# FFN gate/up phase: a second Strassen–Winograd level for the S4·B22 products of paired column blocks, with scratch moved into `um` and a small `t2` pool

A Trainium2 kernel in Tile, reviewed for correctness before it was run.

## The reference

~~~python
import math
import jax, jax.numpy as jnp
from jax import lax
import numpy as np
D_MODEL = 1024
BATCH = 1
SEQ = 1024
DEPTH = 1
CHUNK = 64
N_ATTN_HEADS = 8
HEAD_DIM = 64
ATTN_WIDTH = N_ATTN_HEADS * HEAD_DIM
CONV_GROUPS = 8
CONV_WIDTH_CH = 512
CONV_K = 3
Q_BLOCK = 128
FFN_HIDDEN = int(math.ceil(8 * D_MODEL / 3 / 256) * 256)
RMS_EPS = 1e-6
_COLS = [ATTN_WIDTH, ATTN_WIDTH, ATTN_WIDTH, N_ATTN_HEADS,
         CONV_WIDTH_CH, CONV_WIDTH_CH, CONV_WIDTH_CH,
         D_MODEL, D_MODEL]
IN_COLS = sum(_COLS)
_SPLITS = list(np.cumsum(_COLS)[:-1])
kernel_name = "hybrid_shortconv_fox_sandwich_block"
def rmsnorm(x, g):
    xf = x.astype(jnp.float32)
    y = xf * lax.rsqrt(jnp.mean(xf * xf, axis=-1, keepdims=True) + RMS_EPS)
    return (y * g.astype(jnp.float32)).astype(x.dtype)
def causal_depthwise_conv(z, w):
    c = z.shape[-1]
    return lax.conv_general_dilated(
        z, w[:, None, :].astype(z.dtype), window_strides=(1,),
        padding=[(CONV_K - 1, 0)], dimension_numbers=("NWC", "WIO", "NWC"),
        feature_group_count=c)
def forgetting_attention(q, k, v, logf):
    s_len = q.shape[1]
    scale = 1.0 / math.sqrt(q.shape[-1])
    c = jnp.cumsum(logf, axis=1).transpose(0, 2, 1)
    outs = []
    for s0 in range(0, s_len, Q_BLOCK):
        s1 = s0 + Q_BLOCK
        logits = jnp.einsum("bqhd,bkhd->bhqk", q[:, s0:s1], k[:, :s1],
                            preferred_element_type=jnp.float32) * scale
        logits = logits + c[:, :, s0:s1, None] - c[:, :, None, :s1]
        qpos = jnp.arange(s0, s1)[:, None]
        kpos = jnp.arange(s1)[None, :]
        logits = jnp.where(kpos <= qpos, logits, -jnp.inf)
        p = jax.nn.softmax(logits, axis=-1)
        outs.append(jnp.einsum("bhqk,bkhd->bqhd", p.astype(v.dtype), v[:, :s1]))
    return jnp.concatenate(outs, axis=1)
def mixer(h, w_in, b_f, conv_w, w_branch, w_out):
    bsz, s_len, _ = h.shape
    proj = jnp.einsum("bsd,dn->bsn", h, w_in)
    q, k, v, f_logit, g_b, g_c, hc, gate_conv, gate_attn = jnp.split(proj, _SPLITS, axis=-1)
    ya = g_b * causal_depthwise_conv(g_c * hc, conv_w)
    shp = (bsz, s_len, N_ATTN_HEADS, HEAD_DIM)
    logf = jax.nn.log_sigmoid(f_logit.astype(jnp.float32) + b_f.astype(jnp.float32))
    yb = forgetting_attention(q.reshape(shp), k.reshape(shp), v.reshape(shp), logf)
    yb = yb.reshape(bsz, s_len, ATTN_WIDTH)
    ya_d = jnp.einsum("bsc,cd->bsd", ya, w_branch[0])
    yb_d = jnp.einsum("bsc,cd->bsd", yb, w_branch[1])
    merged = jax.nn.sigmoid(gate_conv) * ya_d + jax.nn.sigmoid(gate_attn) * yb_d
    return jnp.einsum("bsd,de->bse", merged, w_out)
def swiglu(h, w_gate_up, w_down):
    gu = jnp.einsum("bsd,df->bsf", h, w_gate_up)
    g, u = jnp.split(gu, 2, axis=-1)
    return jnp.einsum("bsf,fd->bsd", jax.nn.silu(g) * u, w_down)
def setup_inputs(seed: int = 0) -> dict:
    key = jax.random.key(seed)
    ks = jax.random.split(key, 12)
    f32 = jnp.float32
    def nrm(k, shape, fan_in):
        return jax.random.normal(k, shape, f32) * (fan_in ** -0.5)
    def gain(k):
        return 1.0 + 0.05 * jax.random.normal(k, (DEPTH, D_MODEL), f32)
    return {
        "x": jax.random.normal(ks[0], (BATCH, SEQ, D_MODEL), f32),
        "norm_mix_pre": gain(ks[1]),
        "norm_mix_post": gain(ks[2]),
        "w_in": nrm(ks[3], (DEPTH, D_MODEL, IN_COLS), D_MODEL),
        "b_f": 2.0 + 0.5 * jax.random.normal(ks[4], (DEPTH, N_ATTN_HEADS), f32),
        "conv_w": nrm(ks[5], (DEPTH, CONV_K, CONV_WIDTH_CH), CONV_K),
        "w_branch": nrm(ks[6], (DEPTH, 2, ATTN_WIDTH, D_MODEL), ATTN_WIDTH),
        "w_out": nrm(ks[7], (DEPTH, D_MODEL, D_MODEL), D_MODEL),
        "norm_ffn_pre": gain(ks[8]),
        "norm_ffn_post": gain(ks[9]),
        "w_gate_up": nrm(ks[10], (DEPTH, D_MODEL, 2 * FFN_HIDDEN), D_MODEL),
        "w_down": nrm(ks[11], (DEPTH, FFN_HIDDEN, D_MODEL), FFN_HIDDEN),
    }
def reference(x, norm_mix_pre, norm_mix_post, w_in, b_f, conv_w, w_branch, w_out,
              norm_ffn_pre, norm_ffn_post, w_gate_up, w_down):
    for l in range(DEPTH):
        h = rmsnorm(x, norm_mix_pre[l])
        m = mixer(h, w_in[l], b_f[l], conv_w[l], w_branch[l], w_out[l])
        x = x + rmsnorm(m, norm_mix_post[l])
        h = rmsnorm(x, norm_ffn_pre[l])
        f = swiglu(h, w_gate_up[l], w_down[l])
        x = x + rmsnorm(f, norm_ffn_post[l])
    return x
_drawn_inputs = setup_inputs
def setup_inputs(seed=0):
    import zlib
    import numpy as np
    out = dict(_drawn_inputs(seed))
    spreads = {}
    factors = {}
    for name, (base, spread) in spreads.items():
        noise = np.random.default_rng([zlib.crc32(name.encode()), seed]).standard_normal(out[name].shape)
        drawn = base * np.exp(spread * noise) if base else spread * noise
        out[name] = __import__('jax').numpy.asarray(drawn.astype(out[name].dtype))
    for name, factor in factors.items():
        out[name] = (out[name] * factor).astype(out[name].dtype)
    return out
~~~

## The kernel before

This version passed the check below.

Parts that the change does not touch are left out, as marked.

~~~python
from collections import defaultdict, deque
from contextlib import ExitStack
from types import SimpleNamespace
import concourse.bass as bass
import concourse.tile as tile
from concourse import mybir
from concourse.masks import make_identity, make_upper_triangular
from concourse._compat import with_exitstack
F32 = mybir.dt.float32
F32R = mybir.dt.float32r
AF = mybir.ActivationFunctionType
ALU = mybir.AluOpType
PSUM = bass.MemoryType.PSUM
DRAM = bass.MemoryType.DRAM
P = 128
S = 1024
D = 1024
KT = D // P
ST = S // P
NC = 512
H = 8
HD = 64
AW = 512
FH = 2816
NF = FH // P
NK = NF // 2
NG = (NK + 1) // 2
EPS = 1e-6
BIG = 1e30
C_Q, C_K, C_V = 0, 512, 1024
C_GB, C_GC, C_HC = 1544, 2056, 2568
C_GATE_C, C_GATE_A = 3080, 4104
VF = AW + H
HV = VF // 2
TAIL = 4
NPRE = 11
# ... lines 37 to 55 left out
):
# ... lines 57 to 59 left out
    class InOrder:
        def __init__(self, name):
            self.name, self.engine = name, getattr(bass_nc, name)
        def __getattr__(self, name):
# ... lines 64 to 79 left out
    def pool(name, bufs=1, side="left", space=None):
# ... lines 81 to 89 left out
        return stack.enter_context(tc.tile_pool(**kw)), stack.close
# ... lines 91 to 94 left out
    def sub(o, a, b):
        nc.vector.tensor_tensor(o, a, b, op=ALU.subtract)
    def mul(o, a, b):
        nc.vector.tensor_tensor(o, a, b, op=ALU.mult)
    def pinned(call, *names):
# ... lines 100 to 107 left out
    def split(hi, lo, src):
        copy(hi, src)
        sub(lo, src, f32(hi))
    def mm3(ps, a, b, start, stop, **kw):
        ah, al = a
        bh, bl = b
# ... lines 114 to 118 left out
    stat.tile([P, 56], F32, name="pad", bufs=1)
    dpool, _ = pool("dram", space=DRAM)
    c_dram = dpool.tile([H, S], F32, name="c_dram")
    v_dram = dpool.tile([S, AW], F32, name="v_dram")
    x2_dram = dpool.tile([S, D], F32, name="x2_dram")
    qk_dram = [dpool.tile([2, P, S], F32, name=f"qk_dram{j}") for j in range(4)]
    ya_dram = [dpool.tile([P, S], F32, name=f"ya_dram{m}") for m in range(4)]
    a_dram = {
        o: [dpool.tile([2, P, NC], F32, name=f"a_dram{o}{g}") for g in range(NG)]
        for o in ("A11", "A12", "A22", "S1", "S2", "S3", "S4")
    }
    pre_dram = [dpool.tile([2, P, NC], F32, name=f"pre_dram{f}") for f in range(NPRE)]
    ri_dram = [dpool.tile([2, S], F32, name=f"ri_dram{j}") for j in range(4)]
    wo_dram = dpool.tile([7, 4, P, 2, NC], F32, name="wo_dram")
    wb_dram = dpool.tile([7, 2, P, 2, NC], F32, name="wb_dram")
    sg_dram = [dpool.tile([2, P, S], F32, name=f"sg_dram{d}") for d in range(8)]
    cw = cpool.tile([P, 4, 4], F32, name="cw")[:, :3, :]
    bf = cpool.tile([P, 2 * H], F32, name="bf")[:, :H]
    ff = cpool.tile([P, ST, H], F32, name="ff")
    ident = cpool.tile([P, P], F32, name="ident")
    make_identity(bass_nc, ident)
    tri = cpool.tile([P, P], F32, name="tri")
    make_upper_triangular(bass_nc, tri)
    ones = cpool.tile([P, P], F32, name="ones")
    nc.vector.memset(ones, 1.0)
    mask = cpool.tile([P, P], F32, name="mask")
    def bcast_row(row, p, by=None, **kw):
        g = p.tile([P, row.shape[-1]], F32, **kw)
        (by or nc.sync).dma_start(g, row.partition_broadcast(P))
        return g
    def st_tile(name, w=1):
        return stat.tile([P, w], F32, tag=name, name=name)
    def rms_scale(ssq, rest=None, tile_=st_tile, w=1):
        return rms_finish(*rms_root(ssq, rest, tile_, w), tile_, w)
    def rms_root(ssq, rest=None, tile_=st_tile, w=1):
        va, sq = (tile_(n, w) for n in ("va", "sq"))
        eps = -0.5 * EPS if rest is None else rest[1]
# ... lines 156 to 173 left out
    def z_tile(name, dt=F32, w=S):
        return zp.tile([P, S], dt, tag="z", name=name, bufs=2)[:, :w]
    h_pool, h_close = pool("h1", side="right")
    def h_pair(name, shape):
        return [h_pool.tile(shape, F32R, name=f"{name}{t}") for t in "hl"]
# ... lines 179 to 185 left out
    ap.tile([P, 32], F32, name="pad")
# ... lines 187 to 189 left out
    def load_x(st):
        xt = ax.tile([P, D], F32, tag="x", name="xt", bufs=3)
# ... lines 192 to 194 left out
    def vf_tile(tag="vf", dt=F32):
        return ap.tile([P, VF + 8], dt, tag=tag, name=tag, bufs=6)[:, :VF]
    def wv_tile():
        k = len(wrs)
        wrs.append(
            ax.tile([P, VF], F32, tag="wr", name="wr", bufs=4) if k < 4 else vf_tile()
# ... lines 201 to 204 left out
    ap.tile([P, D], F32, tag="hn", name="room", bufs=2)
# ... lines 206 to 208 left out
    gm = ax.tile([P, D], F32, name="gm")
# ... lines 210 to 222 left out
    wvh, wvl = (
        av.tile([P, KT, 2, HV + 12], F32R, name=n)[:, :, :, :HV] for n in ("wvh", "wvl")
    )
    spin = psa.tile([P, 4, P], F32, tag="mm", name="spin")
    for _ in range(33):
        nc.tensor.transpose(spin[:, 0, :], ident, ident)
    def split_wv(k, halves="hl"):
        wr = wrs[k].rearrange("p (n c) -> p n c", n=2)
        if "h" in halves:
# ... lines 232 to 234 left out
    def norm_sum(st):
        xt = xq.popleft()
        hn = ap.tile([P, D], F32, tag="hn", name="hn", bufs=2)
# ... lines 238 to 251 left out
    hraw = ah.tile([P, KT, NC], F32, name="hraw")
    def turned(hn, q):
        tp = psa.tile([P, 4, P], F32, tag="mm", name="tp")
# ... lines 255 to 258 left out
    def upper(st, tps):
        ss = slice(st * P, (st + 1) * P)
        ops = [tuple(t[:, :, ss] for t in b) for b in (hB11, hB21)]
        def rest():
            for q in range(2):
                copy(hraw[:, 4 * q : 4 * q + 4, ss], tps[q])
        return ops, rest
    def turn(st, hn):
# ... lines 267 to 280 left out
        copy(b12, tps[0])
        def rest():
            t12, t34 = (
                z_tile(n).rearrange("p (t k s) -> p t k s", t=2, k=4) for n in ("t12", "t34")
# ... lines 285 to 292 left out
    def w0_tiles():
        return [
            w0.tile([P, KT, P], dt, tag=n, name=n, bufs=1)
            for n, dt in (("r0", F32), ("h0", F32R), ("l0", F32R))
        ]
    PASSES = dict(hh=(0, wvh), lh=(1, wvh), hl=(0, wvl))
    def v_bank():
        return psa.tile([P, 2, NC], F32, tag="pv", name="pv", bufs=2)
    def v_mm(pv, ops, k, which, start=False, stop=False):
        half, w = PASSES[which]
        for n in range(2):
# ... lines 304 to 307 left out
    def v_out(st, pv):
        vs = av.tile([P, VF + 8], F32, tag="vs", name="vs", bufs=2)[:, :VF]
        copy(vs.rearrange("p (n c) -> p n c", n=2), pv[:, :, :HV])
        nc.gpsimd.dma_start(v_dram[st * P : (st + 1) * P, :], vs[:, :AW])
        return lambda: add(ff[:, st, :], vs[:, AW:VF], bf)
    def v_tile(st, ops, first=None):
        pv = v_bank()
        for k in range(KT):
# ... lines 316 to 331 left out
    def norm_halves():
        xt = xq.popleft()
        hn = ap.tile([P, D], F32, tag="hn", name="hn", bufs=2)
# ... lines 335 to 367 left out
    for k in range(2):
        v0(k, "hh", start=k == 0)
    v0(0, "hl")
    for k in range(2):
        v0(k, "lh")
    v0(1, "hl")
    for k in (2, 3):
        v0(k, "hh")
        v0(k, "lh")
    v0(4, "hh")
    tp1 = [turned(hn1, q) for q in range(2)]
    v0(4, "lh")
    for k in (5, 6, 7):
        for which in ("hh", "lh"):
            v0(k, which)
    v0(2, "hl")
    op1, rest1 = upper(1, tp1)
    for k in (3, 4):
        split_wv(k, "l")
        v0(k, "hl")
    high(op1[0], tp1[0])
    low(op1[0], tp1[0])
# ... lines 390 to 395 left out
    def v1(k, which, **kw):
        v_mm(pv1, op1, k, which, **kw)
    for which in ("hh", "lh", "hl"):
        for k in range(4):
            v1(k, which, start=which == "hh" and k == 0)
    v0(5, "hl")
    for which in ("hh", "lh"):
        for k in range(4, KT):
            v1(k, which)
# ... lines 405 to 409 left out
    for k in (6, 7):
        v0(k, "hl", stop=k == 7)
    ff0 = v_out(0, pv0)
    rest1()
    for k in range(4, KT):
        v1(k, "hl", stop=k == 7)
    hn = three
    ff1 = v_out(1, pv1)
# ... lines 418 to 420 left out
    nc.vector.tensor_scalar(mask, mask, BIG, None, op0=ALU.mult)
    strict[0] = ("vector", "scalar")
    for st in range(2, ST):
        ops, rest = cur
        if st < 4:
            rest()
        if st + 1 < ST:
            cur = turn(st + 1, hn)
# ... lines 429 to 435 left out
        if st + 3 == ST:
            ax_close()
            w0, w0_close = pool("w0", side="right")
            r0, h0, l0 = w0_tiles()
            nc.sync.dma_start(r0, win[:, C_Q : C_Q + P].rearrange("(k p) m -> p k m", p=P))
            split(h0, l0, r0)
        if st + 1 == ST:
            strict[0] = ("vector", "scalar")
        v_tile(st, ops, rest if st + 1 == ST else None)
        if 4 <= st < ST - 1:
            rest()
        if st > 2:
            strict[0] = ()
    ah_close()
    av_close()
# ... lines 451 to 453 left out
    def flat(t):
        return t.rearrange("p a b -> p (a b)")
    def kblk(t):
        return t.rearrange("p (a b) -> p a b", b=P)
    def wtile(tag, bufs, dt=F32, shape=(P, KT, P)):
        return wpool.tile(list(shape), dt, tag=tag, name=tag, bufs=bufs)
    def raw_t():
        return wtile("raw", 3)
    def hi_t():
        return wtile("hi", 4, F32R)
    def lo_t():
        return wtile("lo", 3, F32R)
    def s4_t():
        return wtile("s4", 1, F32, (P, 4, P))
    def s4h_t():
        return wtile("s4h", 2, F32R, (P, 4, P))
    def s4l_t():
        return wtile("s4l", 2, F32R, (P, 4, P))
    def kmaj(src):
        return src.rearrange("(k p) m -> p k m", p=P)
    LO, UP = slice(0, 4), slice(4, 8)
    def prep_first(src1, there=None):
        if there is None:
            r1 = raw_t()
            nc.sync.dma_start(r1, kmaj(src1))
            h1, l1 = hi_t(), lo_t()
            split(h1, l1, r1)
        else:
            r1, h1, l1 = there
        return dict(A11=(h1[:, LO], l1[:, LO]), A12=(h1[:, UP], l1[:, UP])), r1
    def prep_rest(src2, r1, behind=False):
        r2 = raw_t()
        nc.sync.dma_start(r2, kmaj(src2))
        a11, a12, a21, a22 = r1[:, LO], r1[:, UP], r2[:, LO], r2[:, UP]
        sx = wtile("sx", 1)
        s2, s3 = sx[:, LO], sx[:, UP]
        (pinned if behind else lambda call, _: call())(lambda: sub(s3, a11, a21), "vector")
        s1 = a21
        add(s1, a21, a22)
        sub(s2, s1, a11)
        hx, lx = hi_t(), lo_t()
        split(hx, lx, sx)
        h2, l2 = hi_t(), lo_t()
        split(h2, l2, r2)
        s4 = s4_t()
        sub(s4, a12, s2)
        h4, l4 = s4h_t(), s4l_t()
        split(h4, l4, s4)
        return dict(
            S2=(hx[:, LO], lx[:, LO]), S3=(hx[:, UP], lx[:, UP]),
            S1=(h2[:, LO], l2[:, LO]), A22=(h2[:, UP], l2[:, UP]),
            S4=(h4, l4),
        )
    def prep_pair(src1, src2):
        w, r1 = prep_first(src1)
        return {**w, **prep_rest(src2, r1)}
    def prep_rest_alone(src1, src2):
        r1 = raw_t()
        nc.sync.dma_start(r1, kmaj(src1))
        return prep_rest(src2, r1, True)
    def bank(psp, name):
        return psp.tile([P, NC], F32, tag="mm", name=name)
    def prod(ps, w, b, first):
        (ah, al), (bh, bl) = w, b
        kw = {} if first else dict(skip_group_check=True)
        for k in range(4):
            mm3(
                ps,
                (ah[:, k, :], al[:, k, :]),
                (bh[:, k, :], bl[:, k, :]),
                first and k == 0,
                k == 3,
                **kw,
            )
    def t_(tmp, name):
        return tmp.tile([P, NC], F32, tag=name, name=name)
    def strassen_firsts(ws, hb, psp, tmp):
        b1s = [bank(psp, "b1") for _ in ws]
        p1s = [t_(tmp, "c21") for _ in ws]
        for w, b1, p1 in zip(ws, b1s, p1s):
            prod(b1, w["A11"], hb[B11], True)
            copy(p1, b1)
        for w, b1 in zip(ws, b1s):
            prod(b1, w["A12"], hb[B21], False)
        return list(zip(b1s, p1s))
    def strassen(w, hb, psp, tmp, p1=None, mid=None):
        b1 = None
        if p1 is None:
            b1 = bank(psp, "b1")
            prod(b1, w["A11"], hb[B11], True)
            p1 = t_(tmp, "c21")
            copy(p1, b1)
        b2, b3 = bank(psp, "b2"), bank(psp, "b3")
        prod(b2, w["S2"], hb[T2], True)
        c12 = t_(tmp, "c12")
        add(c12, p1, b2)
        prod(b3, w["S1"], hb[T1], True)
        c22 = t_(tmp, "c22")
        add(c22, p1, b3)
        if b1 is not None:
            prod(b1, w["A12"], hb[B21], False)
        prod(b2, w["S3"], hb[T3], False)
        add(c22, c22, b2)
        if mid is not None:
            mid()
        prod(b3, w["S4"], hb[B22], False)
        add(c12, c12, b3)
        prod(b2, w["A22"], hb[T4], False)
        c21 = p1
        add(c21, p1, b2)
        return b1, c12, c21, c22
    class Pairs:
        def __init__(self, srcs, prep=None):
            self.srcs = deque(srcs)
            self.q = deque()
            self.prep = prep or prep_pair
        def more(self):
            if self.srcs and len(self.q) < 2:
                self.q.append(self.prep(*self.srcs.popleft()))
        def get(self, more=True):
            while more and len(self.q) < 2 and self.srcs:
                self.more()
            return self.q.popleft()
    t0_, t0_close = pool("att0")
    pp, pp_close = pool("p", 2)
    pst, pst_close = pool("pst", space=PSUM)
    psm, psm_close = pool("psm", 6, space=PSUM)
    def wcols(c0):
        return win[:, c0 : c0 + P]
# ... lines 583 to 587 left out
    jobs += [("gate", d, C_GATE_C + d * P, C_GATE_A + d * P) for d in range(8)]
    pairs = Pairs([(wcols(a), wcols(b)) for _, _, a, b in jobs[2:]])
    def forget_sums():
        tmp = s4_t().rearrange("p a b -> p (a b)").rearrange("p (n s h) -> n p s h", n=8, s=ST)
        names = ["na", "ea", "u1", "ln", "d1", "ru", "logf", "pre"]
        def ft(name):
# ... lines 594 to 606 left out
        nc.vector.reciprocal(ru, u1)
        mul(d1, d1, ru)
        add(ln, ln, d1)
        logf = ft("logf")
        nc.vector.scalar_tensor_tensor(logf, ff, 0.0, ln, op0=ALU.min, op1=ALU.subtract)
        pre = ft("pre")
        nc.gpsimd.memset(pre[:, 0, :], 0.0)
        for st in range(1, ST):
            add(pre[:, st, :], pre[:, st - 1, :], logf[:, st - 1, :])
        return logf, pre
    def forget_store(logf, pre):
        cps = bank(psm, "cps")[:, : ST * H].rearrange("p (s h) -> p s h", s=ST)
        nc.tensor.matmul(cps, tri, logf, start=True, stop=False)
        nc.tensor.matmul(cps, ones, pre, start=False, stop=True)
        cs_ = t0_.tile([P, H, ST], F32, name="cs_")
        copy(cs_, cps.rearrange("p s h -> p h s"))
        return cs_
    def forget_turn(cs_):
        ctp = bank(psm, "ctp")[:, :P]
        nc.tensor.transpose(ctp[: H * ST, :], cs_.rearrange("p h s -> p (h s)"), ident)
        cT = t0_.tile([H * ST, P], F32, tag="cT", name="cT")
        copy(cT, ctp[: H * ST, :])
        nc.gpsimd.dma_start(c_dram.rearrange("h (s p) -> (h s) p", p=P), cT)
    def cb_of(j, e, again=False):
        key = j, e, again
        if key not in cbs:
            p = t1 if j % 2 and not again else t0_
            by = nc.sync if j else nc.gpsimd
            cbs[key] = bcast_row(c_dram[2 * j + e], p, by, tag="cb", name="cb", bufs=2)
        return cbs[key]
# ... lines 637 to 657 left out
    def load_v(j):
        if j:
            t = t1.tile([P, ST, P], F32, tag="v", name="v", bufs=2)
# ... lines 661 to 666 left out
    def qk(j, i):
# ... lines 668 to 670 left out
        sps = [pss.tile([P, 2, NC], F32, tag="S", name="sp", bufs=2) for _ in range(1 + wide)]
# ... lines 672 to 695 left out
    def p_tile(t, e):
        if (t, e) not in ps_:
            if t == 1:
                ps_[t, e] = flat(wtile("sx", 1) if e else raw_t())
            else:
                ps_[t, e] = (t1 if t % 2 else t0_).tile([P, S], F32, tag="p", name="pt", bufs=2)
# ... lines 702 to 730 left out
    def turn_bank(t, e, half, engine, at_=None):
# ... lines 732 to 735 left out
        if (t, e) not in ptTs:
            ptTs[t, e] = (
                t1.tile([P, ST, P], F32, tag="pT", name="ptT", bufs=6)
# ... lines 739 to 741 left out
        if at_ is None:
            tps = pss.tile([P, 4, P], F32, tag="T", name="tps", bufs=2)
# ... lines 744 to 758 left out
    NU = len(steps)
    sps, nms, ps_, ptTs = {}, {}, {}, {}
    def step_qk(t):
        j, rows_ = steps[t]
        if j not in rsums:
            rsums[j] = t0_.tile([P, 4 * ST], F32, tag="rsum", name="rsum", bufs=2)[:, : 2 * ST]
        for i in rows_:
            sps[t, i] = qk(j, i)
    def last_pair(w):
        ma, mb = (pst.tile([P, NC], F32, tag=t, name=t) for t in ("ma", "mb"))
        def pr(ps, a, b, first):
            prod(ps, w[a], h1b[b], first)
        c21, c12, c22, c11 = (t_(pp, n) for n in ("c21", "c12", "c22", "so"))
# ... lines 772 to 835 left out
    def wb_load(n):
        kk, c = divmod(n, 4)
        if c == 0:
            wrows[:] = [t0_.tile([P, S], F32, tag="p", name="br", bufs=2) for _ in range(2)]
# ... lines 840 to 847 left out
        h, l = (t0_.tile([P, S], F32R, tag="cb", name=x, bufs=2) for x in ("bh", "bl"))
# ... lines 849 to 872 left out
    WB_AT = (2, 3, 4, 5, 10, 11, 12, 13)
# ... lines 874 to 877 left out
    for ij, (kind, j, _, _) in enumerate(jobs):
# ... lines 879 to 888 left out
        if ij < 2:
            if ij == 0:
                r1 = raw_t()
                nc.sync.dma_start(r1, kmaj(wcols(jobs[1][2])))
                t0_.tile([P, S], F32, tag="p", name="room", bufs=2)
                h1, l1 = (
                    kblk(t0_.tile([P, S], F32R, tag="cb", name=n, bufs=2)) for n in ("h1", "l1")
# ... lines 896 to 923 left out
        if kind == "qk":
            so = pp.tile([P, NC], F32, tag="so", name="so")
# ... lines 926 to 933 left out
        elif kind == "gb":
            for m, parts in ((j, (c11, c12)), (j + 1, (c21, c22))):
                zt = zts.pop(m)
                for n in range(2):
                    o = n * NC
                    ot = pp.tile([P, NC], F32, tag="so", name="ot")
# ... lines 940 to 953 left out
        else:
            so = c11
            strict[0] = ()
            if ij < len(jobs) - 1:
                so = pp.tile([P, NC], F32, tag="so", name="so")
# ... lines 959 to 973 left out
    um = um_pool.tile([P, KT, S], F32, name="um")
    yb_pool, yb_close = pool("yb", side="right")
    yb = yb_pool.tile([P, 4, S], F32, tag="yb", name="yb", bufs=1)
    tp_, tp_close = pool("att3")
    def halves_of(n):
        return [
            tp_.tile([P, 4, NC], F32R, tag=f"y{t}{n}", name=f"y{t}{n}", bufs=1) for t in "hl"
        ]
    ya2 = [halves_of(n) for n in range(2)]
    def sg_tile():
        return tp_.tile([P, NC], F32, tag="sg", name="sg", bufs=4)
# ... lines 985 to 1014 left out
    def branch_a(d, n, psp, tag):
        ns = (n1, n2)[n]
        ps = psp.tile([P, NC], F32, tag=tag, name="pba")
# ... lines 1018 to 1024 left out
    FILL = [(d, n) for n in range(2) for d in range(2)]
# ... lines 1026 to 1033 left out
    def inverse_rows(j, psp, tag, bufs=1):
        tr = psp.tile([P, 4, P], F32, tag=tag, name="tr", bufs=bufs)[: 2 * ST, 0, :]
        nc.tensor.transpose(tr, invs[j], ident)
        def drain():
            rT = t0_.tile([H * ST, P], F32, tag="cT", name="rT")[: 2 * ST]
# ... lines 1039 to 1043 left out
            rb = rbs[j] = tp_.tile([P, S], F32, tag="rb", name="rb", bufs=1)
# ... lines 1045 to 1050 left out
    def pv_pair(t):
        j, rows_ = steps[t]
        k0 = 0
        for i in rows_:
            if i % 4 == 3:
                po[0] = pst.tile([P, 4, P], F32, tag="ma", name="po")
# ... lines 1057 to 1143 left out
    for t in range(2, NU + 2):
# ... lines 1145 to 1161 left out
        if t == NU:
            lasts = []
            for e, engines in enumerate((("ACT", "DVE"), ("DVE", "ACT"))):
                two = pss.tile([P, 2, NC], F32, tag="S", name="tps2", bufs=2)
# ... lines 1166 to 1220 left out
    def x_tile(n, p=None):
# ... lines 1222 to 1225 left out
        return p.tile([P, 2, 4, NC], F32R, tag=tag, name=f"x{n}", bufs=1)
# ... lines 1227 to 1231 left out
    PAIRS = ST // 2
# ... lines 1233 to 1259 left out
    temps = wx.tile([P, 8, NC], F32, tag="x2", name="temps", bufs=1)
    p_s = [
        x for _ in range(2) for x in kept_halves(t0_.tile([P, S], F32, tag="cb", name="p_s", bufs=2))
    ]
    v_s, u_s = ([temps[:, 4 * i + u, :] for u in range(4)] for i in range(2))
    def gate(d, ns, sg=None):
        sg = sg_tile() if sg is None else sg
        nc.sync.dma_start(sg, sg_dram[d][1, :, ns])
        return sg
    def prod_b(ps, o, u, b, first):
        (wh, wl), (bh, bl) = wb[o], tb[b]
        kw = {} if first else dict(skip_group_check=True)
        for k in range(2):
# ... lines 1273 to 1276 left out
            )
    def merge(d, ns, t, c, sg):
        if d == KT - 1:
            nc.scalar.activation(sg, sg, AF.Sigmoid)
# ... lines 1281 to 1299 left out
    pbanks = [psm.tile([P, NC], F32, tag="mm", name="pbp") for _ in range(4)]
# ... lines 1301 to 1316 left out
    tb[B21] = tuple(
        t0_.tile([P, S], F32R, tag="p", name="b21", bufs=2).rearrange("p (k c) -> p k c", k=2)
# ... lines 1319 to 1323 left out
    vbanks = [psm.tile([P, NC], F32, tag="mm", name="pbv") for _ in range(4)]
# ... lines 1325 to 1385 left out
    def st2(name, bufs=2):
        return ep.tile([P, 2], F32, tag=name, name=name, bufs=bufs)
    def scale2(ssq):
        return rms_scale(ssq, None, lambda n, w: st2(n), 2)
    def square(src, acc):
        junk = ep.tile([P, NC], F32, tag="junk", name="junk")
# ... lines 1392 to 1396 left out
    for i in range(1, PAIRS):
        sums(i, ep.tile([P, 4, P], F32, name="s3") if i == 3 else sx[:, 4 * i - 4 : 4 * i])
    strict[0] = ()
    def load_xt(st):
        xt = ep.tile([P, D], F32, name="xt") if st % 3 == 2 else z_tile("xt")
# ... lines 1402 to 1408 left out
    def first(i):
        b1s[i] = pk.tile([P, NC], F32, tag="p1", name="p1")
        prod(b1s[i], firsts[i]["A11"], wob[B11], True)
        t = raw_t() if i < 3 else ep.tile([P, KT, P], F32, name="keep")
# ... lines 1413 to 1440 left out
    def p_s3(i):
        prod(b1s[i], rests[i]["S3"], wob[T3], False)
        c22s[i] = t_(fe, "c22")
        def keep():
            copy(c22s[i], b1s[i])
            add(c22s[i], c22s[i], b3s[i])
# ... lines 1447 to 1455 left out
    def e_norm(i):
# ... lines 1457 to 1459 left out
        tt = keeps[i], ep.tile([P, D], F32, tag="t", name="tt", bufs=1)
# ... lines 1461 to 1481 left out
    def e_turn(i):
        for e in range(2):
            st = 2 * i + e
            ss = slice(st * P, (st + 1) * P)
            for q in range(2):
                tp = psm.tile([P, 4, P], F32, tag="mm", name="tp")
                def turns():
                    for k in range(4):
                        kt = 4 * q + k
                        nc.tensor.transpose(
                            tp[:, k, :], turned[i][e][:, kt * P : (kt + 1) * P], ident
                        )
                pinned(turns, "tensor")
                ahead(lambda: copy(um[:, 4 * q : 4 * q + 4, ss], tp))
    for step in (first, second):
        step(0)
        step(1)
    for step in (first, second):
        step(2)
        step(3)
    wo[B22] = x_tile(0)
    wob[B22] = both(wo[B22])
    for k in range(4):
        load_wo(B22, k)
    def f_src(f):
        return wgu[:, f * P : (f + 1) * P], wgu[:, FH + f * P : FH + (f + 1) * P]
    FIRSTS = [*range(2, NPRE), 0, 1]
    begun, kept = {}, {}
    def f_begin(n, b1, p1):
        f = FIRSTS[n]
        w, _ = prep_first(f_src(f)[0])
        prod(b1, w["A11"], hb[B11], True)
        pinned(lambda: copy(p1, b1), *(("scalar",) if n >= 8 else ()))
        if f > 1:
            nc.gpsimd.dma_start(pre_dram[f][0], p1)
        begun[n] = w, b1, p1
    def f_end(n, c11):
        f = FIRSTS[n]
        w, b1, p1 = begun.pop(n)
        prod(b1, w["A12"], hb[B21], False)
        copy(c11, b1)
        if f > 1:
            nc.gpsimd.dma_start(pre_dram[f][1], c11)
        else:
            kept[f] = p1, c11
    h2b11 = x_tile(1)
    hb = [both(h2b11)]
    def half_split(b, i):
        ss = slice(2 * i * P, (2 * i + 2) * P)
        split(hb[b][0][:, :, ss], hb[b][1][:, :, ss], um[:, (LO, UP)[b], ss])
    def h2_sums(sl):
        a = slice(sl * P, (sl + 1) * P)
        b = slice(NC + sl * P, NC + (sl + 1) * P)
        b11, b12 = um[:, 0:4, a], um[:, 0:4, b]
        b21, b22 = um[:, 4:8, a], um[:, 4:8, b]
        u, w = wtile("sx", 1), kblk(z_tile("w"))
        sub(u[:, LO], b12, b11)
        sub(u[:, UP], b22, u[:, LO])
        sub(w[:, LO], b22, b12)
        sub(w[:, UP], b21, u[:, UP])
        for o, t in ((T2, u[:, UP]), (T1, u[:, LO]), (T3, w[:, LO]), (T4, w[:, UP])):
            split(hb[o][0][:, :, a], hb[o][1][:, :, a], t)
    rests = [rest_ops(0)]
    p_s2(0)
    p_s1(0)
    for i in range(PAIRS):
# ... lines 1548 to 1552 left out
        if i > 1:
            e_turn(i - 2)
            half_split(B11, i - 2)
        if i + 1 < PAIRS:
            p_s2(i + 1)
        if i == 2:
            hb.append(both(x_tile(2)))
        if i > 1:
            half_split(B21, i - 2)
        p_s4(i)
        p_a22(i)
        e_norm(i)
    hb.append(None)
    hb += [both(x_tile(n, p)) for n, p in ((0, wx), (3, wx), (4, wy), (5, wy))]
    sx = flat(wtile("sx", 1))
    early = [sx[:, n1], sx[:, n2], t_(fe, "c22"), t_(fe, "c22")]
    def begin_early(f):
        if f == 2:
            raw_t()
        f_begin(f, pk.tile([P, NC], F32, tag="p1", name="b1"), early[f])
    def end_early(f):
        f_end(f, flat(s4_t()))
    begin_early(0)
    e_turn(2)
# ... lines 1577 to 1582 left out
    end_early(2)
    end_early(3)
    ep_close()
    fe_close()
    psm_close()
    pk_close()
    psm, psm_close = pool("psm4", 8, space=PSUM)
    hc_pool, hc_close = pool("hc")
    fp, fp_close = pool("f", 2)
    hch = hc_pool.tile([P, 4, NC], F32R, name="hch")
    hcl = hc_pool.tile([P, 4, NC], F32R, name="hcl")
    hb[B22] = hch, hcl
    def first_tile(n, name, slot):
        f = FIRSTS[n]
        return um[:, slot, (n1, n2)[f]] if f < 2 else t_(fp, name)
    for n in range(4, NPRE + 1):
        if n < NPRE:
            f_begin(n, bank(psm, "b1"), first_tile(n, "c21", 7))
        if n > 4:
            f_end(n - 1, first_tile(n - 1, "c12", 6))
        if n < 8:
            h2_sums(n - 4)
        if n == 8:
            for sl in range(4):
                a = slice(sl * P, (sl + 1) * P)
                b = slice(NC + sl * P, NC + (sl + 1) * P)
                pinned(lambda: split(hch[:, :, a], hcl[:, :, a], um[:, UP, b]), "scalar")
    wd = wdn.rearrange("(k h p) d -> h p k d", h=2, p=P)
    def pairs_of(t):
        return flat(t).rearrange("p (a b) -> p a b", a=2)
    def y_slot(f):
        return um[:, 4 * (f // 2 % 2) + f % 2, :]
    def y_sums(k):
        y1, y2 = y_slot(2 * k), y_slot(2 * k + 1)
        u = um[:, 4 * (k % 2) + 2 : 4 * (k % 2) + 4, :].rearrange("p a (b c) -> p (a b) c", b=2)
        ops = dict(A11=y1[:, n1], A12=y2[:, n1], A22=y2[:, n2])
        ops |= {f"S{n + 1}": u[:, n] for n in range(4)}
        add(ops["S1"], y1[:, n2], ops["A22"])
        sub(ops["S3"], ops["A11"], y1[:, n2])
        sub(ops["S2"], ops["S1"], ops["A11"])
        sub(ops["S4"], ops["A12"], ops["S2"])
        for o, t in ops.items():
            nc.gpsimd.dma_start(a_dram[o][k // 2][k % 2], t)
    rest = Pairs([f_src(f) for f in range(NPRE)], prep_rest_alone)
    for _ in range(2):
        rest.more()
    whole = Pairs([f_src(f) for f in range(NPRE, NF)])
    for f in range(NF):
        if f < NPRE:
            if f in kept:
                p1, g1 = kept[f]
            else:
                p1 = t_(fp, "c21")
                nc.gpsimd.dma_start(p1, pre_dram[f][0])
                g1 = z_tile("c11", w=NC)
                nc.gpsimd.dma_start(g1, pre_dram[f][1])
            _, g2, u1_, u2 = strassen(rest.get(False), hb, psm, fp, p1, rest.more)
        else:
            g1, g2, u1_, u2 = strassen(whole.get(), hb, psm, fp)
        if f == NPRE - 1:
            whole.q.append(whole.prep(*whole.srcs.popleft()))
        yf = y_slot(f)
        sgs = z_tile("sgf")
        for g, u, ns in ((g1, u1_, n1), (g2, u2, n2)):
            sg = sgs[:, ns]
            nc.scalar.activation(sg, g, AF.Sigmoid)
            mul(sg, sg, g)
            mul(yf[:, ns], sg, u)
        if f % 2:
            y_sums(f // 2)
        if f == NF - 2:
            ra, rb = pairs_of(raw_t()), pairs_of(raw_t())
            nc.sync.dma_start(ra, a_dram["A11"][0].rearrange("k p c -> p k c"))
            nc.sync.dma_start(rb, wd[0][:, 0:2, n1])
            down0 = [(pairs_of(hi_t()), pairs_of(lo_t())) for _ in range(2)]
            split(*down0[0], ra)
            split(*down0[1], rb)
    fp_close()
    hc_close()
    wy_close()
    wx_close()
    yb_close()
    gp, gp_close = pool("g")
    gfo = gp.tile([P, D], F32, name="gfo")
    tl = [gp.tile([P, 2, NC], F32, name=f"tl{g}") for g in range(NG)]
    gp.tile([P, D], F32, tag="x2", name="room", bufs=4)
    gp.tile([P, 2, NC], F32, tag="graw", name="room", bufs=4)
    tk = [gp.tile([P, 2, NC], F32, name=f"tk{g}") for g in range(NG)]
    count = {"raw": 0, "ops": 1}
    SETS = TAIL
    def cut(t, g):
        return t[:, : min(2, NK - 2 * g)]
    def g_tile(tag, bufs, dt=F32):
        return gp.tile([P, 2, NC], dt, tag=tag, name=tag, bufs=bufs)
    def d_raw():
        count["raw"] += 1
        n = count["raw"]
        return pairs_of(raw_t()) if n < 3 or n % 2 else g_tile("graw", 4)
    def d_ops():
        n = count["ops"] % SETS
        count["ops"] += 1
        hi = [
            pairs_of(hi_t()) if 2 * n + x < 4 else g_tile("ghi", 2 * SETS - 4, F32R)
            for x in range(2)
        ]
        lo = [
            pairs_of(lo_t()) if 2 * n + x < 3 else g_tile("glo", 2 * SETS - 3, F32R)
            for x in range(2)
        ]
        return (hi[0], lo[0]), (hi[1], lo[1])
    def load_w(h, cols, g, t=None):
        t = cut(d_raw() if t is None else t, g)
        nc.sync.dma_start(t, wd[h][:, 2 * g : min(2 * g + 2, NK), cols])
        return t
    def moving(o, g):
        k, l = cut(tk[g], g), cut(tl[g], g)
        if o == "B11":
            load_w(0, n1, g, k)
            return k, None
        if o == "B21":
            w = load_w(1, n1, g)
            def then():
# ... lines 1705 to 1707 left out
            return w, then
        if o == "T1":
            def then():
                load_w(1, n2, g, l)
                sub(k, l, k)
            return k, then
        if o == "B22":
            def then():
                load_w(0, n1, g, l)
                sub(l, k, l)
            return l, then
        if o == "T2":
            return k, lambda: sub(k, load_w(1, n1, g), k)
        return l if o == "T3" else k, None
    def prep_down(a, b, g):
        ra = cut(d_raw(), g)
        nc.sync.dma_start(
            ra, a_dram[a][g].rearrange("k p c -> p k c")[:, : min(2, NK - 2 * g)]
        )
        rb, then = moving(b, g)
        ha, hb_ = d_ops()
        ha, hb_ = (tuple(cut(t, g) for t in x) for x in (ha, hb_))
        split(*ha, ra)
        split(*hb_, rb)
        if then is not None:
            then()
        return ha, hb_
    prods = [
        ("A11", "B11"), ("A12", "B21"), ("S1", "T1"), ("S4", "B22"),
        ("S2", "T2"), ("S3", "T3"), ("A22", "T4"),
    ]
    jobs_d = deque([(a, b, g) for a, b in prods for g in range(NG)][1:])
    ready = deque([down0])
    def get_down():
        while jobs_d and len(ready) < 3:
            ready.append(prep_down(*jobs_d.popleft()))
        return ready.popleft()
    def banks():
        return [bank(psm, "pd") for _ in range(4)]
    def down(acc, ops, k, sl, start, stop, first):
        (ah, al), (bh, bl) = ops
        ss = slice(sl * P, (sl + 1) * P)
        kw = {} if first else dict(skip_group_check=True)
        mm3(
            acc[sl], (ah[:, k, ss], al[:, k, ss]), (bh[:, k, :], bl[:, k, :]),
            start, stop, **kw,
        )
    def product(acc, first, done, tail=1, between=None):
        for g in range(NG - tail):
            ops = get_down()
            for k in range(min(2, NK - 2 * g)):
                for sl in range(4):
                    at = 2 * g + k
                    down(acc, ops, k, sl, first and at == 0, at == NK - 1, first)
            if between and g < 4:
                between(g)
        if between:
# ... lines 1765 to 1767 left out
        for sl in range(4):
            for g, ops in late:
                for k in range(min(2, NK - 2 * g)):
                    down(acc, ops, k, sl, False, 2 * g + k == NK - 1, first)
            done(sl)
    def quarter(slot):
        return [um[:, slot + sl // 2, (sl % 2) * NC : (sl % 2 + 1) * NC] for sl in range(4)]
    p1, c22, c11, c12 = (quarter(s_) for s_ in (4, 6, 0, 2))
    def wide(name, w=4):
        return gp.tile([P, w], F32, name=name)
    sums = {n: wide(f"sum_{n}") for n in ("c11", "c12", "c22", "c21", "both", "rest", "neg")}
    wide("pad", 72)
    def sq_scale(o, c, key, sl):
        junk = gp.tile([P, NC], F32, tag="junk", name="junk", bufs=2)
        nc.scalar.activation(junk, c, AF.Square, accum_out=sums[key][:, sl : sl + 1])
        mul(o, c, gfo[:, n1 if key in ("c11", "c21") else n2])
    def load_x2(tile_):
        xt = gp.tile([P, D], F32, tag="x2", name="x2t", bufs=4)
# ... lines 1786 to 1835 left out
_INS = [
# ... lines 1837 to 1839 left out
_OUTS = [((1, S, D), "float32")]
def kernel(**inputs):
# ... lines 1842 to 1850 left out
    for name in _INS:
        a = _np.ascontiguousarray(inputs[name])
        arrays[f"in_{name}_dram"] = a
        args.append(
            nc.dram_tensor(
# ... lines 1856 to 1858 left out
    for i, (shape, dtype) in enumerate(_OUTS):
        dt = _mybir.dt.from_np(_np.dtype(dtype))
        args.append(nc.dram_tensor(f"out_{i}_dram", shape, dt, kind="ExternalOutput").ap())
# ... lines 1862 to 1866 left out
~~~

## The change

Column blocks 12 to 21 of the gate/up projection are taken two at a time, so that their two `S4 * B22` products form one larger product that can take a second Winograd level of seven quarter-size products instead of eight. `b_level` builds the second-level right operands once from `hch`/`hcl`, and `a_level` builds the left operands per pair from the two kept S4 tiles. `two_blocks` interleaves the products of both blocks in a fixed tensor-engine order so that the hi/lo weight slots turn over in time. Per-block temporaries move to free rows of `um`, and the space of the closed `f` pool goes to T2, T3 and T4.

~~~diff
--- before.py
+++ after.py
@@ -480,9 +480,9 @@
             split(h1, l1, r1)
         else:
             r1, h1, l1 = there
         return dict(A11=(h1[:, LO], l1[:, LO]), A12=(h1[:, UP], l1[:, UP])), r1
-    def prep_rest(src2, r1, behind=False):
+    def prep_rest(src2, r1, behind=False, keep=None):
         r2 = raw_t()
         nc.sync.dma_start(r2, kmaj(src2))
         a11, a12, a21, a22 = r1[:, LO], r1[:, UP], r2[:, LO], r2[:, UP]
         sx = wtile("sx", 1)
@@ -494,17 +494,19 @@
         hx, lx = hi_t(), lo_t()
         split(hx, lx, sx)
         h2, l2 = hi_t(), lo_t()
         split(h2, l2, r2)
-        s4 = s4_t()
+        ops = dict(
+            S2=(hx[:, LO], lx[:, LO]), S3=(hx[:, UP], lx[:, UP]),
+            S1=(h2[:, LO], l2[:, LO]), A22=(h2[:, UP], l2[:, UP]),
+        )
+        s4 = a12 if keep == "there" else s4_t()
         sub(s4, a12, s2)
+        if keep:
+            return {**ops, "S4": s4, "raw": r1}
         h4, l4 = s4h_t(), s4l_t()
         split(h4, l4, s4)
-        return dict(
-            S2=(hx[:, LO], lx[:, LO]), S3=(hx[:, UP], lx[:, UP]),
-            S1=(h2[:, LO], l2[:, LO]), A22=(h2[:, UP], l2[:, UP]),
-            S4=(h4, l4),
-        )
+        return {**ops, "S4": (h4, l4)}
     def prep_pair(src1, src2):
         w, r1 = prep_first(src1)
         return {**w, **prep_rest(src2, r1)}
     def prep_rest_alone(src1, src2):
@@ -1609,56 +1611,210 @@
                 pinned(lambda: split(hch[:, :, a], hcl[:, :, a], um[:, UP, b]), "scalar")
     wd = wdn.rearrange("(k h p) d -> h p k d", h=2, p=P)
     def pairs_of(t):
         return flat(t).rearrange("p (a b) -> p a b", a=2)
+    def y_base(k):
+        return 4 * (k % 2) if k < 4 else 0
     def y_slot(f):
-        return um[:, 4 * (f // 2 % 2) + f % 2, :]
+        return um[:, y_base(f // 2) + f % 2, :]
     def y_sums(k):
         y1, y2 = y_slot(2 * k), y_slot(2 * k + 1)
-        u = um[:, 4 * (k % 2) + 2 : 4 * (k % 2) + 4, :].rearrange("p a (b c) -> p (a b) c", b=2)
+        u = um[:, y_base(k) + 2 : y_base(k) + 4, :].rearrange(
+            "p a (b c) -> p (a b) c", b=2
+        )
         ops = dict(A11=y1[:, n1], A12=y2[:, n1], A22=y2[:, n2])
         ops |= {f"S{n + 1}": u[:, n] for n in range(4)}
         add(ops["S1"], y1[:, n2], ops["A22"])
         sub(ops["S3"], ops["A11"], y1[:, n2])
         sub(ops["S2"], ops["S1"], ops["A11"])
         sub(ops["S4"], ops["A12"], ops["S2"])
         for o, t in ops.items():
             nc.gpsimd.dma_start(a_dram[o][k // 2][k % 2], t)
+    def gated(f, ns, g, u):
+        y = y_slot(f)[:, ns]
+        nc.scalar.activation(y, g, AF.Sigmoid)
+        mul(y, y, g)
+        mul(y, y, u)
+    class Later:
+        slots = dict(c21=4, c12=5, c22=6)
+        def __init__(self):
+            self.count = dict.fromkeys(self.slots, 0)
+        def tile(self, shape, dt, tag, name):
+            self.count[tag] += 1
+            return um[:, self.slots[tag], (n1, n2)[self.count[tag] % 2]]
+    first2, last2 = slice(0, 2), slice(2, 4)
+    left, right = slice(0, NC // 2), slice(NC // 2, NC)
+    def quarters(t):
+        return {B11: t[:, first2, left], B21: t[:, last2, left], B22: t[:, last2, right]}
+    def b_level():
+        hh, ll = quarters(hch), quarters(hcl)
+        b12 = hch[:, first2, right], hcl[:, first2, right]
+        room = [um[:, 7, n].rearrange("p (a b) -> p a b", a=2) for n in (n1, n2)]
+        za = z_tile("tsum").rearrange("p (n a b) -> n p a b", n=2, a=2)
+        r1, r2, r3, r4 = room[0], room[1], za[0], za[1]
+        h = {o: f32(t) for o, t in hh.items()}
+        l = {o: f32(t) for o, t in ll.items()}
+        h12, l12 = (f32(t) for t in b12)
+        t2h, t2l, t3h, t3l, t4h, t4l = (
+            t2.tile([P, 2, NC // 2], F32R, name=f"t2{n}{x}") for n in range(3) for x in "hl"
+        )
+        sub(r1, h12, h[B11])
+        sub(r3, l12, l[B11])
+        add(r1, r1, r3)
+        sub(r2, h[B22], r1)
+        add(r2, r2, l[B22])
+        split(t2h, t2l, r2)
+        sub(r3, h[B22], h12)
+        sub(r4, l[B22], l12)
+        add(r3, r3, r4)
+        split(t3h, t3l, r3)
+        sub(r4, h[B21], r2)
+        add(r4, r4, l[B21])
+        split(t4h, t4l, r4)
+        split(*b12, r1)
+        ops = {o: (hh[o], ll[o]) for o in (B11, B21, B22)}
+        return {**ops, T1: b12, T2: (t2h, t2l), T3: (t3h, t3l), T4: (t4h, t4l)}
+    def a_level(s4, raw):
+        a11, a12, a21, a22 = s4[:, first2], s4[:, last2], raw[:, 4:6], raw[:, 6:8]
+        s3_ = raw[:, first2]
+        h0, l0 = s4h_t(), s4l_t()
+        split(h0, l0, s4)
+        sub(s3_, a11, a21)
+        add(a21, a21, a22)
+        sub(a11, a21, a11)
+        sub(a12, a12, a11)
+        h1, l1 = s4h_t(), s4l_t()
+        split(h1, l1, raw[:, UP])
+        za, zb = (kblk(z_tile(n, F32R)) for n in ("l2a", "l2b"))
+        split(za[:, LO], za[:, UP], s4)
+        split(zb[:, first2], zb[:, last2], s3_)
+        return dict(
+            A11=(h0[:, first2], l0[:, first2]), A12=(h0[:, last2], l0[:, last2]),
+            S1=(h1[:, first2], l1[:, first2]), A22=(h1[:, last2], l1[:, last2]),
+            S2=(za[:, 0:2], za[:, 4:6]), S4=(za[:, 2:4], za[:, 6:8]),
+            S3=(zb[:, first2], zb[:, last2]),
+        )
+    def prod2(ps, o, b, first=False):
+        (ah, al), (bh, bl) = o, b
+        for k in range(2):
+            mm3(
+                ps, (ah[:, k, :], al[:, k, :]), (bh[:, k, :], bl[:, k, :]),
+                first and k == 0, k == 1, skip_group_check=True,
+            )
+    def prep_even(f):
+        a, b = f_src(f)
+        w, r1 = prep_first(a)
+        return {**w, **prep_rest(b, r1, keep="own")}
+    def prep_odd(f, even):
+        a, b = f_src(f)
+        w, r1 = prep_first(a)
+        w |= prep_rest(b, r1, keep="there")
+        return w, a_level(even["S4"], r1)
+    class Block:
+        def __init__(self, f, w):
+            self.f, self.w = f, w
+        def a11(self):
+            self.b1, self.p1 = bank(psm, "b1"), t_(later, "c21")
+            prod(self.b1, self.w["A11"], hb[B11], True)
+            copy(self.p1, self.b1)
+        def s2(self):
+            self.b2, self.c12 = bank(psm, "b2"), t_(later, "c12")
+            prod(self.b2, self.w["S2"], hb[T2], True)
+            add(self.c12, self.p1, self.b2)
+        def s1(self):
+            self.b3, self.c22 = bank(psm, "b3"), t_(later, "c22")
+            prod(self.b3, self.w["S1"], hb[T1], True)
+            add(self.c22, self.p1, self.b3)
+        def a12(self):
+            prod(self.b1, self.w["A12"], hb[B21], False)
+        def s3(self):
+            prod(self.b2, self.w["S3"], hb[T3], False)
+            add(self.c22, self.c22, self.b2)
+        def a22(self):
+            prod(self.b2, self.w["A22"], hb[T4], False)
+            add(self.p1, self.p1, self.b2)
+            gated(self.f, n1, self.b1, self.p1)
+        def end(self):
+            gated(self.f, n2, self.c12, self.c22)
+    def two_blocks(x, y, w2, more):
+        zb_ = bank(psm, "zb")
+        tq = um[:, 7, n1]
+        for step in (x.a11, x.s2, x.s1, x.a12, x.s3):
+            step()
+        more()
+        for step in (y.a11, x.a22, y.s2, y.s1, y.a12, y.s3):
+            step()
+        prod2(zb_[:, right], w2["S1"], hb2[T1], True)
+        prod2(zb_[:, left], w2["A11"], hb2[B11])
+        copy(tq[:, left], zb_[:, left])
+        prod2(x.b3[:, left], w2["A12"], hb2[B21])
+        prod2(x.b3[:, right], w2["S4"], hb2[B22])
+        add(x.c12, x.c12, x.b3)
+        prod2(y.b3[:, left], w2["A22"], hb2[T4])
+        add(y.c12, y.c12, y.b3)
+        prod2(zb_[:, left], w2["S2"], hb2[T2])
+        copy(tq[:, right], zb_[:, left])
+        add(x.c12, x.c12, tq)
+        add(x.c12[:, right], x.c12[:, right], zb_[:, right])
+        x.end()
+        y.a22()
+        prod2(zb_[:, left], w2["S3"], hb2[T3])
+        for n in (left, right):
+            add(y.c12[:, n], y.c12[:, n], zb_[:, left])
+        add(y.c12[:, right], y.c12[:, right], zb_[:, right])
+        y.end()
+    def down_first():
+        ra, rb = pairs_of(raw_t()), pairs_of(raw_t())
+        nc.sync.dma_start(ra, a_dram["A11"][0].rearrange("k p c -> p k c"))
+        nc.sync.dma_start(rb, wd[0][:, 0:2, n1])
+        ops = [(pairs_of(hi_t()), pairs_of(lo_t())) for _ in range(2)]
+        split(*ops[0], ra)
+        split(*ops[1], rb)
+        return ops
     rest = Pairs([f_src(f) for f in range(NPRE)], prep_rest_alone)
     for _ in range(2):
         rest.more()
-    whole = Pairs([f_src(f) for f in range(NPRE, NF)])
-    for f in range(NF):
-        if f < NPRE:
-            if f in kept:
-                p1, g1 = kept[f]
-            else:
-                p1 = t_(fp, "c21")
-                nc.gpsimd.dma_start(p1, pre_dram[f][0])
-                g1 = z_tile("c11", w=NC)
-                nc.gpsimd.dma_start(g1, pre_dram[f][1])
-            _, g2, u1_, u2 = strassen(rest.get(False), hb, psm, fp, p1, rest.more)
+    for f in range(NPRE):
+        if f in kept:
+            p1, g1 = kept[f]
         else:
-            g1, g2, u1_, u2 = strassen(whole.get(), hb, psm, fp)
+            p1 = t_(fp, "c21")
+            nc.gpsimd.dma_start(p1, pre_dram[f][0])
+            g1 = z_tile("c11", w=NC)
+            nc.gpsimd.dma_start(g1, pre_dram[f][1])
+        _, g2, u1_, u2 = strassen(rest.get(False), hb, psm, fp, p1, rest.more)
         if f == NPRE - 1:
-            whole.q.append(whole.prep(*whole.srcs.popleft()))
-        yf = y_slot(f)
-        sgs = z_tile("sgf")
-        for g, u, ns in ((g1, u1_, n1), (g2, u2, n2)):
-            sg = sgs[:, ns]
-            nc.scalar.activation(sg, g, AF.Sigmoid)
-            mul(sg, sg, g)
-            mul(yf[:, ns], sg, u)
+            lone = prep_pair(*f_src(NPRE))
+        gated(f, n1, g1, u1_)
+        gated(f, n2, g2, u2)
         if f % 2:
             y_sums(f // 2)
-        if f == NF - 2:
-            ra, rb = pairs_of(raw_t()), pairs_of(raw_t())
-            nc.sync.dma_start(ra, a_dram["A11"][0].rearrange("k p c -> p k c"))
-            nc.sync.dma_start(rb, wd[0][:, 0:2, n1])
-            down0 = [(pairs_of(hi_t()), pairs_of(lo_t())) for _ in range(2)]
-            split(*down0[0], ra)
-            split(*down0[1], rb)
     fp_close()
+    t2, t2_close = pool("t2")
+    later = Later()
+    even = prep_even(NPRE + 1)
+    g1, g2, u1_, u2 = strassen(lone, hb, psm, later)
+    gated(NPRE, n1, g1, u1_)
+    gated(NPRE, n2, g2, u2)
+    y_sums(NPRE // 2)
+    ahead_of = {}
+    for f in range(NPRE + 1, NF, 2):
+        odd, w2 = prep_odd(f + 1, even)
+        if f == NPRE + 1:
+            hb2 = b_level()
+        x, y = Block(f, even), Block(f + 1, odd)
+        def more():
+            if f + 2 < NF:
+                ahead_of["even"] = prep_even(f + 2)
+            else:
+                ahead_of["down"] = down_first()
+        strict[0] = ("tensor",)
+        two_blocks(x, y, w2, more)
+        strict[0] = ()
+        even = ahead_of.get("even")
+        y_sums(f // 2)
+    down0 = ahead_of["down"]
+    t2_close()
     hc_close()
     wy_close()
     wx_close()
     yb_close()
~~~

## The check

The check is the build for the chip, then a run in the instruction-level simulator with its race detector on. The run must end, and the outputs must be finite and agree with the reference within bounds. The ways it can end:

A. it passes
B. a data race: two accesses to the same memory (SBUF, PSUM or DRAM) that nothing orders, a PSUM bank conflict among them
C. a semaphore race: a wait that different increments can meet, or an increment or clear that is not ordered with a wait and can change what the wait sees
D. deadlock or hang: instructions wait on each other for ever, whether the build finds the cycle, the simulator stops, or the run times out
E. NaN or inf turns up in an output or on the way
F. wrong values: finite, but they differ from the reference by more than the check allows
G. a read of memory that was never written or still holds another tile's data, or an access out of bounds
H. the build refuses the kernel: no space, an operand or instruction that the hardware rules do not allow, or a check of the builder such as low-precision accumulation
I. the chip stops the program with an error

## The review, before the run

**Slots of tag `z` (least trust).** `z_tile` reads `zp.tile([P, S], dt, tag="z", name=name, bufs=2)`, so two slots exist. In the first trip (f = 12) the code runs `odd, w2 = prep_odd(f + 1, even)` and only then `hb2 = b_level()`.

- `prep_odd` ends in `a_level`, which first writes `l2a` and `l2b`: `split(za[:, LO], za[:, UP], s4)` and `split(zb[:, first2], zb[:, last2], s3_)`. The earlier `z` tiles, the `c11` loads, are finished by `gated(10)`. These two tiles therefore take both slots.
- `b_level` takes a third tile, `z_tile("tsum")`. Its first write is `sub(r3, l12, l[B11])`, which needs `l2a` or `l2b` released.
- `l2a` holds second-level S2 and S4. One of its readers is `prod2(zb_[:, left], w2["S2"], hb2[T2])`. T2 is split from `r2`, computed from `r1` after `add(r1, r1, r3)`, and `r3` lives in `tsum`.
- `l2b` holds S3. Its reader is `prod2(zb_[:, left], w2["S3"], hb2[T3])`, and T3 is split directly from `r3`.

So `tsum` waits for `l2a` or `l2b`, each of those waits for a product, and each product waits for `tsum`. Reordering other ready work cannot break this, because first writes of one tag keep code order. Only one `z` tile would be needed if `b_level` ran before `prep_odd`.

**Tags `hi` (4) and `lo` (3).** `l1_O` waits for `x.a12`, `lx_O` for `x.s3` and `l2_O` for `x.a22`. `hx_O` waits for `x.a12` and `h2_O` for `x.s3`. The forced tensor order puts each release before its need: `x.a22` stands before `y.s2`. The next even block's tiles wait on `x.a22`, `y.a12`, `y.s3` and `y.a22`, none of which needs them. Safe.

**Tags `raw` (3), `sx` (1), `s4` (1), `s4h`/`s4l` (2).** The odd block reuses `r1[:, UP]` in place, and only one `s4` tile lives per pair. All last reads precede the next first write in code order. Safe.

**Lone block 11.** `prep_even(12)` precedes `strassen(lone, ...)`. The old `whole.get()` prepared block 12 ahead in the same way. Safe.

**PSUM.** Seven banks per pair (three each plus `zb`) fit the eight of `psm4`. `zb_[:, right]` starts with `first=True`, which clears the written bits of the whole bank. The first `zb_[:, left]` product therefore overwrites and later ones add. This is the two-groups idiom on the Trainium skill page "PSUM — Partial Sum Buffer". The right half is complete before the left begins. No second start hits `x.b3` or `y.b3`.

**Algebra.** The left operands are S3 = a11−a21, S1 = a21+a22, S2 = S1−a11 and S4 = a12−S2. T4 = b21−T2 makes its product additive. The x side gets q1+q2 and q1+q6+q5+q3; the y side gets q1+q6+q7+q4 and q1+q6+q7+q5. All four quarters are right, and P5 is already in `b3`. The in-place order in `a_level` reads each value before overwriting it.

**Right operands.** `split(*b12, r1)` overwrites a quarter of `hch`/`hcl`. The last level-one use of B22 is the lone block, earlier in the code. Hi and lo parts are both summed, so precision holds.

**`um` rows.** From k = 4, y and its sums use rows 0–3, `Later` uses rows 4–6 with alternating halves, and row 7 serves `room` and then `tq`. Dependencies inside this one tile are tracked. Safe.

**Space.** T2–T4 take 6 × 2 KiB, which is what the closed `f` pool held (3 tags × 2 × 2 KiB). The closing order stays a stack. Safe.

Chances: A 6%, B 1%, C 1%, D 86%, E 0.5%, F 2%, G 1%, H 2%, I 0.5%

Forecast: D

## The result

The version deadlocked.

~~~text
DeadlockException: Deadlock detected!
Tile tsum_8686 (needed by I-8694, InstTensorTensor from kernel.py::65) is waiting for a slot of tag 'z' of pool 'z' (bufs=2); all of that tag's slots are held by l2a_8680, l2b_8681.
Tile s4h_8989 (needed by I-8991, InstActivation from kernel.py::65) is waiting for a slot of tag 's4h' (without tag= or offset=, a tile's tag is its name) of pool 'w' (bufs=2); all of that tag's slots are held by s4h_8668, s4h_8676.
Tile raw_9075 (needed by I-9076, InstDMACopy from kernel.py::65) is waiting for a slot of tag 'raw' (without tag= or offset=, a tile's tag is its name) of pool 'w' (bufs=3); all of that tag's slots are held by raw_8785, raw_8968, raw_8974.
Tile hi_8970 (needed by I-8972, InstActivation from kernel.py::65) is waiting for a slot of tag 'hi' (without tag= or offset=, a tile's tag is its name) of pool 'w' (bufs=4); all of that tag's slots are held by hi_8663, hi_8781, hi_8791, hi_8795.
Tile lo_8796 (needed by I-8798, InstTensorTensor from kernel.py::65) is waiting for a slot of tag 'lo' (without tag= or offset=, a tile's tag is its name) of pool 'w' (bufs=3); all of that tag's slots are held by lo_8664, lo_8782, lo_8792.
If the tiles on a line above must be live at the same time, raise bufs= for their tag or give some of them another tag.
  line 2018, in kernel: with _tile.TileContext(nc) as tc:
~~~

## The repair

A later version passed the same check. Against the failing version:

~~~diff
--- before.py
+++ after.py
@@ -1642,21 +1642,20 @@
             self.count[tag] += 1
             return um[:, self.slots[tag], (n1, n2)[self.count[tag] % 2]]
     first2, last2 = slice(0, 2), slice(2, 4)
     left, right = slice(0, NC // 2), slice(NC // 2, NC)
     def quarters(t):
         return {B11: t[:, first2, left], B21: t[:, last2, left], B22: t[:, last2, right]}
     def b_level():
         hh, ll = quarters(hch), quarters(hcl)
         b12 = hch[:, first2, right], hcl[:, first2, right]
-        room = [um[:, 7, n].rearrange("p (a b) -> p a b", a=2) for n in (n1, n2)]
-        za = z_tile("tsum").rearrange("p (n a b) -> n p a b", n=2, a=2)
-        r1, r2, r3, r4 = room[0], room[1], za[0], za[1]
+        room = [um[:, s_, n].rearrange("p (a b) -> p a b", a=2) for s_ in (7, 2) for n in (n1, n2)]
+        r1, r2, r3, r4 = room
         h = {o: f32(t) for o, t in hh.items()}
         l = {o: f32(t) for o, t in ll.items()}
         h12, l12 = (f32(t) for t in b12)
         t2h, t2l, t3h, t3l, t4h, t4l = (
             t2.tile([P, 2, NC // 2], F32R, name=f"t2{n}{x}") for n in range(3) for x in "hl"
         )
         sub(r1, h12, h[B11])
         sub(r3, l12, l[B11])
         add(r1, r1, r3)
@@ -1730,25 +1729,25 @@
             prod(self.b2, self.w["S3"], hb[T3], False)
             add(self.c22, self.c22, self.b2)
         def a22(self):
             prod(self.b2, self.w["A22"], hb[T4], False)
             add(self.p1, self.p1, self.b2)
             gated(self.f, n1, self.b1, self.p1)
         def end(self):
             gated(self.f, n2, self.c12, self.c22)
     def two_blocks(x, y, w2, more):
-        zb_ = bank(psm, "zb")
         tq = um[:, 7, n1]
         for step in (x.a11, x.s2, x.s1, x.a12, x.s3):
             step()
         more()
         for step in (y.a11, x.a22, y.s2, y.s1, y.a12, y.s3):
             step()
+        zb_ = bank(psm, "zb")
         prod2(zb_[:, right], w2["S1"], hb2[T1], True)
         prod2(zb_[:, left], w2["A11"], hb2[B11])
         copy(tq[:, left], zb_[:, left])
         prod2(x.b3[:, left], w2["A12"], hb2[B21])
         prod2(x.b3[:, right], w2["S4"], hb2[B22])
         add(x.c12, x.c12, x.b3)
         prod2(y.b3[:, left], w2["A22"], hb2[T4])
         add(y.c12, y.c12, y.b3)
         prod2(zb_[:, left], w2["S2"], hb2[T2])
@@ -1789,24 +1788,24 @@
         if f % 2:
             y_sums(f // 2)
     fp_close()
     t2, t2_close = pool("t2")
     later = Later()
     even = prep_even(NPRE + 1)
     g1, g2, u1_, u2 = strassen(lone, hb, psm, later)
     gated(NPRE, n1, g1, u1_)
     gated(NPRE, n2, g2, u2)
-    y_sums(NPRE // 2)
     ahead_of = {}
     for f in range(NPRE + 1, NF, 2):
         odd, w2 = prep_odd(f + 1, even)
         if f == NPRE + 1:
             hb2 = b_level()
+            y_sums(NPRE // 2)
         x, y = Block(f, even), Block(f + 1, odd)
         def more():
             if f + 2 < NF:
                 ahead_of["even"] = prep_even(f + 2)
             else:
                 ahead_of["down"] = down_first()
         strict[0] = ("tensor",)
         two_blocks(x, y, w2, more)
         strict[0] = ()
~~~

## Which parts matter

Each of these was run through the same check:

- only the part of the repair at lines 1651 to 1653 (from `room = [um[:, 7, n].rearrange("p (a b) -> p a b", a=2) for n in (n1, n`) of the failing version: passed the check
- only the part of the repair at lines 1746 to 1746 (from `prod2(zb_[:, right], w2["S1"], hb2[T1], True)`) of the failing version: deadlocked, as before
- only the part of the repair at lines 1798 to 1798 (from `y_sums(NPRE // 2)`) of the failing version: deadlocked, as before
- only the part of the repair at lines 1804 to 1804 (from `x, y = Block(f, even), Block(f + 1, odd)`) of the failing version: deadlocked, as before

## Why

**The fault.** Tag `z` has two slots: `zp.tile([P, S], dt, tag="z", name=name, bufs=2)`. The first trip of the pair loop (f = 12) asks for three `z` tiles, and the first two cannot be released until the third has been used.

In code order, `odd, w2 = prep_odd(f + 1, even)` comes first. Its `a_level` writes `za` and `zb`, named `l2a` and `l2b`, through `split(za[:, LO], za[:, UP], s4)` and `split(zb[:, first2], zb[:, last2], s3_)`. They take both slots.

The waiter comes next. `hb2 = b_level()` allocates `z_tile("tsum")`, whose first write is `sub(r3, l12, l[B11])`. First writes of one tag keep code order, so `tsum` cannot go ahead of the two.

The reads that would release the holders come last, in `two_blocks`:

- `l2a` is released only after `prod2(zb_[:, left], w2["S2"], hb2[T2])`. T2 is split from `r2`, `r2` is computed from `r1`, and `r1` passes through `add(r1, r1, r3)`. `r3` is half of `tsum`.
- `l2b` is released only after `prod2(zb_[:, left], w2["S3"], hb2[T3])`. T3 is split from `r3` itself.

So `tsum` waits for two tiles whose last readers need `tsum`. That is the tool's first line: `tsum_8686` waits, with the slots held by `l2a_8680, l2b_8681`.

**The other four lines follow.** The first second-level product, `prod2(zb_[:, right], w2["S1"], hb2[T1], True)`, needs T1, which is split from `r1`. `strict[0] = ("tensor",)` appears to hold every later tensor instruction behind it; the body of `InOrder` is left out, so this is inferred.

- `s4h_8668` and `s4h_8676` stay held because the second-level products that read them never run.
- Each block makes three `hi` and three `lo` tiles. Counting from the last ones before `s4h_8668`, `hi_8663` and `lo_8664` are `h2` and `l2` of block 13. Their last reader is `y.a22`, which stands behind the stuck products.
- By the same count, `lo_8796` is the third `lo` of block 14 and waits for `lo_8664`. Its raw source `raw_8785` then cannot be released.
- `hi_8970`, `s4h_8989` and `raw_9075` belong to later preparation and queue behind these.

**The repair.** The change at lines 1651 to 1653 is the cure. It takes all four scratch pieces from `um`, `for s_ in (7, 2) for n in (n1, n2)`, so `b_level` no longer asks for a `z` tile. The cycle loses the slot wait that closed it, so this is a real cure. That part alone passed the check, which also shows that the other four lines were consequences.

Row 2 is usable because by then it holds only sums that `y_sums` writes and sends out by DMA. Even with `y_sums(NPRE // 2)` still before `b_level`, as in that run, the scratch writes have to follow the reads of those sums: the DMAs, and the subtractions that read S1 and S2.

The other listed parts each deadlocked as before. These are the new place of `zb_ = bank(psm, "zb")`, the removal of `y_sums(NPRE // 2)` from its old place, and its insertion after `b_level`. A tile gets its slot at its first write, so moving the `bank` call does not change when the slot is taken. Moving `y_sums` spares `b_level` a wait on that call's DMAs out of row 2, but does not touch tag `z`.

**Not settled.** Whether calling `b_level` before `prep_odd` would also pass is not run, nor is a third `z` slot. The slot wait and the data dependences close the first cycle without help from the strict tensor order. Whether the other lines would still be printed without the strict tensor order is not run either.

## On a chip

The build raised `DeadlockException`, so no program reached a chip. Two slots, the fixed order of first writes and the data dependences leave no order in which `tsum` can get a slot, so this is more than a checker's objection. This rests on the code and the tool message; nothing shown was run on a chip.

## The review in hindsight

The review forecast D and named the tool's first line: `tsum` waiting on tag `z` behind `l2a` and `l2b`. The deciding step was to list the `z` tiles in order of first write across `prep_odd` and `b_level`, then ask for each holder which product reads it last and where that product's right operand comes from. It followed S2 to T2 to `r1` to `r3`, and S3 to T3 to `r3`.

One remark is loose: "Only one `z` tile would be needed if `b_level` ran before `prep_odd`." `l2a` and `l2b` would still need two slots. The point is that `tsum` could then be released without waiting for any later product.

The `hi`/`lo` paragraph says "Safe", yet both tags appear in the message. That does not contradict the review: with only the scratch moved, those tags needed no change and the check passed.

## What to carry to other kernels

When a change adds tiles to a shared tag, list all tiles of that tag in the order of their first writes, across every helper called, and compare the number live at once with `bufs`. For each holder find its last reader, and trace that reader's other operands back to see whether one comes from a tile still waiting for the same tag. If that is so for every holder, no schedule exists with that order of first writes. In a deadlock report with many lines, look for the line whose holders need the waiter itself. Here, freeing that one tag removed all five.
